# A change to a kernel

A Trainium2 kernel in Tile. Each change is traced through the code before it is run; then its result is given, and at the end why.

## The inputs

From the reference program:

~~~python
D_MODEL = 1024
BATCH = 1
SEQ = 1024
DEPTH = 2
GRID_W = 64
CTX_LEN = 256
N_HEADS = 8
N_KV_HEADS = 2
HEAD_DIM = D_MODEL // N_HEADS
Q_PER_KV = N_HEADS // N_KV_HEADS
ROPE_THETA = 10000.0
Q_BLOCK = 128
CONV_WIDTH = D_MODEL // 2
CONV_TAPS = 3
SGU_WIDTH = D_MODEL // 2
SGU_GROUPS = 8
SGU_GROUP_DIM = SGU_WIDTH // SGU_GROUPS
CHUNK = 128
MIX_IN = 3 * CONV_WIDTH + 2 * SGU_WIDTH
MIX_OUT = CONV_WIDTH + SGU_WIDTH
FFN_HIDDEN = -(-8 * D_MODEL // (3 * 256)) * 256
ALPHA = (2.0 * DEPTH) ** 0.25
BETA = (8.0 * DEPTH) ** -0.25
N_EVEN = (DEPTH + 1) // 2
N_ODD = DEPTH // 2
LN_EPS = 1e-5
RMS_EPS = 1e-6
kernel_name = "hybrid_conv_sgu_gqa_prefix_deepnorm"
_drawn_inputs = setup_inputs
def setup_inputs(seed: int = 0) -> dict:
    key = jax.random.key(seed)
    ks = jax.random.split(key, 21)
    f32 = jnp.float32
    nrm = lambda k, shape, s: jax.random.normal(k, shape, f32) * s
    D = D_MODEL
    return {
        "x": nrm(ks[0], (BATCH, SEQ, D), 1.0),
        "c": nrm(ks[1], (BATCH, D), 1.0),
        "ctx": nrm(ks[2], (BATCH, CTX_LEN, D), 1.0),
        "c_ctx": nrm(ks[3], (D,), 1.0),
        "ada_w": nrm(ks[4], (DEPTH, D, 6 * D), 0.5 * D ** -0.5),
        "ada_b": nrm(ks[5], (DEPTH, 6 * D), 0.01),
        "ln_g": 1.0 + nrm(ks[6], (DEPTH, 2, D), 0.05),
        "ln_b": nrm(ks[7], (DEPTH, 2, D), 0.01),
        "ffn_w_in": nrm(ks[8], (DEPTH, D, 2 * FFN_HIDDEN), D ** -0.5),
        "ffn_w_out": nrm(ks[9], (DEPTH, FFN_HIDDEN, D), BETA * FFN_HIDDEN ** -0.5),
        "mix_w_in": nrm(ks[10], (N_EVEN, D, MIX_IN), D ** -0.5),
        "conv_w": nrm(ks[11], (N_EVEN, CONV_TAPS, CONV_WIDTH), CONV_TAPS ** -0.5),
        "sgu_ln_g": 1.0 + nrm(ks[12], (N_EVEN, SGU_WIDTH), 0.05),
        "sgu_ln_b": nrm(ks[13], (N_EVEN, SGU_WIDTH), 0.01),
        "sgu_w": nrm(ks[14], (N_EVEN, SGU_GROUPS, CHUNK, CHUNK), CHUNK ** -0.5),
        "sgu_b": 1.0 + nrm(ks[15], (N_EVEN, SGU_GROUPS, CHUNK), 0.01),
        "mix_w_out": nrm(ks[16], (N_EVEN, MIX_OUT, D), BETA * MIX_OUT ** -0.5),
        "attn_w_qkv": nrm(ks[17], (N_ODD, D, (N_HEADS + 2 * N_KV_HEADS) * HEAD_DIM), D ** -0.5),
        "q_norm_g": 1.0 + nrm(ks[18], (N_ODD, HEAD_DIM), 0.05),
        "k_norm_g": 1.0 + nrm(ks[19], (N_ODD, HEAD_DIM), 0.05),
        "attn_w_out": nrm(ks[20], (N_ODD, N_HEADS * HEAD_DIM, D), BETA * (N_HEADS * HEAD_DIM) ** -0.5),
    }
def setup_inputs(seed=0):
    import zlib
    import numpy as np
    out = dict(_drawn_inputs(seed))
    spreads = {}
    factors = {'ctx': 8.0,
     'c_ctx': 8.0,
     'ada_b': 8.0,
     'ln_b': 2.796,
     'sgu_ln_g': 8.0,
     'sgu_ln_b': 8.0,
     'sgu_b': 8.0,
     'q_norm_g': 8.0,
     'k_norm_g': 8.0}
    for name, (base, spread) in spreads.items():
        noise = np.random.default_rng([zlib.crc32(name.encode()), seed]).standard_normal(out[name].shape)
        drawn = base * np.exp(spread * noise) if base else spread * noise
        out[name] = __import__('jax').numpy.asarray(drawn.astype(out[name].dtype))
    for name, factor in factors.items():
        out[name] = (out[name] * factor).astype(out[name].dtype)
    return out
~~~

## The kernel

This version passes the check below.

~~~python
from contextlib import ExitStack
import concourse.bass as bass
import concourse.tile as tile
from concourse import mybir
from concourse.masks import make_identity
from concourse._compat import with_exitstack
F32 = mybir.dt.float32
F32R = mybir.dt.float32r
AF = mybir.ActivationFunctionType
ALU = mybir.AluOpType
AX = mybir.AxisListType
P = 128
D = 1024
KD = 8
SEQ = 1024
CTX = 256
HID = 2816
NJ = 22
ALPHA = 4.0 ** 0.25
LN_EPS = 1e-5
RMS_EPS = 1e-6
SCALE = 128.0 ** -0.5
@with_exitstack
def hybrid_kernel(ctx: ExitStack, tc: tile.TileContext, A, out):
    nc = tc.nc
    PS = bass.MemoryType.PSUM
    NU = 61
    LASTK = 3
    CF = False
    ENG = [nc.gpsimd]
    const = ctx.enter_context(tc.tile_pool(name="const", bufs=1))
    small = ctx.enter_context(tc.tile_pool(name="small", bufs=2))
    tp = ctx.enter_context(tc.tile_pool(name="tp", bufs=3))
    up = ctx.enter_context(tc.tile_pool(name="up", bufs=NU))
    dp = ctx.enter_context(tc.tile_pool(name="dp", bufs=1, space=bass.MemoryType.DRAM))
    bpA = tc.tile_pool(name="bpA", bufs=3)
    bp = bpA.__enter__()
    wpA = tc.tile_pool(name="wpA", bufs=4)
    wp = wpA.__enter__()
    def U(shape, dt):
        return up.tile(shape, dt, tag="u", name="u")
    def T():
        return tp.tile([P, 512], F32, tag="tt", name="tt", bufs=3)
    def M2(shape):
        return tp.tile(shape, F32, tag="m2", name="m2", bufs=5)
    def after(inst, deps):
        for d in deps:
            tc.add_manual_dep(
                inst.ins, d.ins.name,
                mybir.DependencyInfo(mybir.DependencyClass.NoSync, mybir.DependencyReason.DATA),
                reason="phase order")
    ident = const.tile([P, P], F32, name="ident")
    make_identity(nc, ident)
    mhalf = const.tile([P, 4], F32, name="mhalf")
    nc.vector.memset(mhalf, -0.5)
    cc = const.tile([P, KD, 2], F32, name="cc")
    nc.sync.dma_start(out=cc, in_=A["cc"])
    sc = const.tile([P, KD, 2], F32, name="sc")
    nc.scalar.activation(sc, cc, AF.Silu)
    mrow = dp.tile([2, 2, 6, D], F32, name="mrow")
    def prep(src, gate=None, lo_eng=None):
        wf = wp.tile([P, 1024], F32, tag="wf", name="wf", bufs=4)
        nc.sync.dma_start(out=wf, in_=src)
        if gate is not None:
            nc.vector.tensor_tensor(out=wf, in0=wf, in1=gate, op=ALU.mult)
        hi = wp.tile([P, 1024], F32R, tag="hi", name="hi", bufs=4)
        nc.scalar.copy(hi, wf)
        lo = wp.tile([P, 1024], F32R, tag="lo", name="lo", bufs=4)
        (lo_eng or nc.vector).tensor_tensor(out=lo, in0=wf, in1=hi.bitcast(F32), op=ALU.subtract)
        return hi, lo
    def mm3(ps, s, m, first, last):
        nc.tensor.matmul(ps, s[0], m[0], start=first, stop=False)
        nc.tensor.matmul(ps, s[0], m[1], start=False, stop=False)
        return nc.tensor.matmul(ps, s[1], m[0], start=False, stop=last)
    def bg_ada():
        todo = [(0, 2, (0, 1)), (0, 3, (0, 1)), (0, 4, (0, 1)), (0, 5, (0, 1)),
                (1, 0, (0, 1)), (1, 1, (0, 1)), (1, 2, (0,)), (1, 3, (0,)), (1, 4, (0,)), (1, 5, (0,))]
        for l, ch, vecs in todo:
            for hf in range(2):
                c0 = ch * D + hf * 512
                ac = bp.tile([P, 2, 512], F32, tag="big", name="ac")
                i1 = nc.gpsimd.memset(ac, 0.0)
                if "start" in marks:
                    after(i1, [marks["start"]])
                for v in vecs:
                    nc.sync.dma_start(out=ac[0:1, v, :], in_=A["ada_b"][l:l + 1, c0:c0 + 512])
                for kp in range(4):
                    aw = bp.tile([P, 2, 512], F32, tag="big", name="aw")
                    i1 = nc.sync.dma_start(
                        out=aw, in_=A["ada_w"][l, kp * 256:(kp + 1) * 256, c0:c0 + 512].rearrange("(a p) n -> p a n", p=P))
                    if "start" in marks:
                        after(i1, [marks["start"]])
                    for a in range(2):
                        for v in vecs:
                            nc.vector.scalar_tensor_tensor(
                                out=ac[:, v, :], in0=aw[:, a, :], scalar=sc[:, kp * 2 + a, v:v + 1],
                                in1=ac[:, v, :], op0=ALU.mult, op1=ALU.add)
                    yield
                rd = bp.tile([P, 2, 512], F32, tag="big", name="rd")
                for v in vecs:
                    nc.gpsimd.partition_all_reduce(rd[:, v, :], ac[:, v, :], P, bass.bass_isa.ReduceOp.add)
                    nc.sync.dma_start(out=mrow[v:v + 1, l, ch, hf * 512:(hf + 1) * 512], in_=rd[0:1, v, :])
                yield
                marks.pop("start", None)
            done.add((l, ch))
        while True:
            yield
    marks = {}
    done = set()
    bg = bg_ada()
    def need(l, ch):
        while (l, ch) not in done:
            next(bg)
    def step(n=1):
        for _ in range(n):
            next(bg)
    def cols(v, l, ch):
        need(l, ch)
        t = const.tile([P, KD], F32, name=f"col{v}{l}{ch}")
        nc.sync.dma_start(out=t, in_=mrow[v, l, ch].rearrange("(k p) -> p k", p=P))
        return t
    def mod_cols(v, l, sub, ln):
        sh, s1 = cols(v, l, 3 * sub), cols(v, l, 3 * sub + 1)
        g, b = lnc[:, ln[0], ln[1], 0, :], lnc[:, ln[0], ln[1], 1, :]
        s = const.tile([P, KD], F32, name=f"ms{v}{l}{sub}")
        o = const.tile([P, KD], F32, name=f"mo{v}{l}{sub}")
        nc.vector.tensor_scalar(out=s1, in0=s1, scalar1=1.0, scalar2=None, op0=ALU.add)
        nc.vector.tensor_tensor(out=s, in0=s1, in1=g, op=ALU.mult)
        nc.vector.tensor_tensor(out=o, in0=s1, in1=b, op=ALU.mult)
        nc.vector.tensor_tensor(out=o, in0=o, in1=sh, op=ALU.add)
        return s, o
    def gate_bc(v, l, ch):
        need(l, ch)
        t = tp.tile([P, D], F32, tag="gate", name="gate", bufs=1)
        nc.sync.dma_start(out=t, in_=mrow[v:v + 1, l, ch, :].partition_broadcast(P))
        return t
    def split_mod(src, s, o, hi, lo, f_act=False):
        n = hi.shape[-1]
        nc.scalar.activation(hi, src, AF.Identity, bias=o, scale=s)
        f = T()
        if f_act:
            nc.scalar.activation(f[:, :n], src, AF.Identity, bias=o, scale=s)
        else:
            nc.vector.tensor_scalar(out=f[:, :n], in0=src, scalar1=s, scalar2=o, op0=ALU.mult, op1=ALU.add)
        return nc.vector.tensor_tensor(out=lo, in0=f[:, :n], in1=hi.bitcast(F32), op=ALU.subtract)
    def split(src, hi, lo):
        nc.scalar.copy(hi, src)
        return nc.vector.tensor_tensor(out=lo, in0=src, in1=hi.bitcast(F32), op=ALU.subtract)
    def ln_norm(a, act=False):
        st = small.tile([P, 2, 6], F32, tag="st", name="st")
        for h in range(2):
            nc.vector.bn_stats(out=st[:, h, :], in_=a[h])
        mv = small.tile([P, 2], F32, tag="mv", name="mv")
        nc.vector.bn_aggr(out=mv, in_=st)
        ve = small.tile([P, 1], F32, tag="ve", name="ve")
        nc.vector.tensor_scalar(out=ve, in0=mv[:, 1:2], scalar1=LN_EPS, scalar2=None, op0=ALU.add)
        rs = small.tile([P, 1], F32, tag="rs", name="rs")
        marks["pow"] = nc.gpsimd.tensor_tensor(out=rs, in0=ve, in1=mhalf[:, 0:1], op=ALU.pow)
        if act:
            nb = small.tile([P, 1], F32, tag="nb", name="nb")
            nc.vector.tensor_scalar(out=nb, in0=mv[:, 0:1], scalar1=rs[:, 0:1], scalar2=-1.0, op0=ALU.mult, op1=ALU.mult)
        for h in range(2):
            if act:
                nc.scalar.activation(a[h], a[h], AF.Identity, bias=nb, scale=rs[:, 0:1])
            else:
                nc.vector.tensor_scalar(out=a[h], in0=a[h], scalar1=mv[:, 0:1], scalar2=rs[:, 0:1],
                                        op0=ALU.subtract, op1=ALU.mult)
    def ln_row(nm, l, i, h, scale=True):
        t = M2([P, 512])
        nc.sync.dma_start(out=t, in_=A[nm][l, i:i + 1, h * 512:(h + 1) * 512].partition_broadcast(P))
        if scale:
            nc.gpsimd.tensor_scalar(out=t, in0=t, scalar1=ALPHA, scalar2=1.0, op0=ALU.mult, op1=ALU.mult)
        return t
    def resid(tiles, l, i, engs, then=None):
        for h in range(2):
            g, b = ln_row("ln_g", l, i, h), ln_row("ln_b", l, i, h)
            for t, a in enumerate(tiles):
                eng = engs[t % len(engs)]
                i1 = eng.tensor_tensor(out=a[h], in0=a[h], in1=g, op=ALU.mult)
                eng.tensor_tensor(out=a[h], in0=a[h], in1=b, op=ALU.add)
                if eng is nc.gpsimd:
                    after(i1, [marks["pow"]])
                if then is not None:
                    then(t, h)
    deferred = []
    def run_deferred():
        while deferred:
            deferred.pop(0)()
    def ln_mod(pp, acc, so):
        n = len(acc) * P
        res = []
        for k in range(KD):
            ps = pp.tile([P, 512], F32, tag="tr", name="tr", bufs=2)
            for i, a in enumerate(acc):
                nc.tensor.transpose(ps[:, i * P:(i + 1) * P], a[k // 4][:, (k % 4) * P:(k % 4 + 1) * P], ident)
            if n == 512:
                hi, lo = U([P, 512], F32R), U([P, 512], F32R)
            else:
                t = U([P, 2, n], F32R)
                hi, lo = t[:, 0, :], t[:, 1, :]
            split_mod(ps[:, :n], so[0][:, k:k + 1], so[1][:, k:k + 1], hi, lo, True)
            res.append((hi, lo))
        return res
    def out_block(pp, acts, ws, acc, groups, xres=None, xscale=1.0):
        K = len(ws)
        for g in groups:
            nt = acts[g][0][0].shape[-1] // P
            for i in range(nt):
                t = g * 4 + i
                if xres is not None:
                    acc[t] = [U([P, 512], F32), U([P, 512], F32)]
                for h in range(2):
                    ps = pp.tile([P, 512], F32, tag="mm", name="mm", bufs=6)
                    for k in range(K):
                        a = acts[g][k]
                        mm3(ps, (a[0][:, i * P:(i + 1) * P], a[1][:, i * P:(i + 1) * P]),
                            (ws[k][0][:, h * 512:(h + 1) * 512], ws[k][1][:, h * 512:(h + 1) * 512]),
                            k == 0, k == K - 1)
                    if xres is not None:
                        xr = M2([P, 512])
                        nc.sync.dma_start(out=xr, in_=xres[t * P:(t + 1) * P, h * 512:(h + 1) * 512])
                        nc.vector.scalar_tensor_tensor(out=acc[t][h], in0=xr, scalar=xscale, in1=ps,
                                                       op0=ALU.mult, op1=ALU.add)
                    else:
                        nc.vector.tensor_tensor(out=acc[t][h], in0=acc[t][h], in1=ps, op=ALU.add)
    def in_tile(pp, w, hT, g):
        ps = pp.tile([P, 512], F32, tag="mm", name="mm", bufs=6)
        n = hT[g][0][0].shape[-1]
        for k in range(KD):
            sl = slice(k * P, (k + 1) * P)
            mm3(ps[:, :n], (w[0][:, sl], w[1][:, sl]), hT[g][k], k == 0, k == KD - 1)
        return ps[:, :n]
    def act_pair(n):
        if n == 512:
            return U([P, 512], F32R), U([P, 512], F32R)
        t = U([P, 2, n], F32R)
        return t[:, 0, :], t[:, 1, :]
    def mixer(pp, hT, v, xsrc, acc, wv=None, hook=None):
        groups = list(range(len(hT)))
        n = hT[0][0][0].shape[-1]
        T_ = n * len(groups)
        nt = T_ // P
        wv = wv or [prep(A["w_v"][i]) for i in range(4)]
        vn = []
        pvs = {}
        if v == 0:
            pvs = {t: pp.tile([P, 512], F32, tag="mm", name="mm", bufs=6) for t in range(4)}
            for k in range(KD):
                ks = slice((k % 2) * 512, (k % 2) * 512 + 512)
                hk, w = hT[0][k], wv[k // 2]
                for t in range(4):
                    mm3(pvs[t], (hk[0][:, t * P:t * P + P], hk[1][:, t * P:t * P + P]), (w[0][:, ks], w[1][:, ks]),
                        k == 0, k == KD - 1)
        for t in range(nt):
            ps = pvs.get(t)
            if ps is None:
                ps = pp.tile([P, 512], F32, tag="mm", name="mm", bufs=6)
                g, c = divmod(t * P, n)
                for k in range(KD):
                    a, w = hT[g][k], wv[k // 2]
                    ks = slice((k % 2) * 512, (k % 2) * 512 + 512)
                    mm3(ps, (a[0][:, c:c + P], a[1][:, c:c + P]), (w[0][:, ks], w[1][:, ks]), k == 0, k == KD - 1)
            y = U([P, 512], F32)
            nc.scalar.activation(y, ps, AF.Gelu)
            st = small.tile([P, 6], F32, tag="st1", name="st1")
            nc.vector.bn_stats(out=st, in_=y)
            mv = small.tile([P, 2], F32, tag="mv", name="mv")
            nc.vector.bn_aggr(out=mv, in_=st)
            ve = small.tile([P, 1], F32, tag="ve", name="ve")
            nc.vector.tensor_scalar(out=ve, in0=mv[:, 1:2], scalar1=LN_EPS, scalar2=None, op0=ALU.add)
            rs = small.tile([P, 1], F32, tag="rs", name="rs")
            marks["pow"] = nc.gpsimd.tensor_tensor(out=rs, in0=ve, in1=mhalf[:, 0:1], op=ALU.pow)
            nc.vector.tensor_scalar(out=y, in0=y, scalar1=mv[:, 0:1], scalar2=rs[:, 0:1], op0=ALU.subtract, op1=ALU.mult)
            vn.append(y)
            step(3 if v == 0 and t >= 4 else 0)
        run_deferred()
        last = None
        npg = n // P
        acts = {g: [] for g in groups}
        def sgu(m):
            w = prep(A["w_m"][12 + m])
            wb = M2([P, 3, P])
            nc.sync.dma_start(out=wb[:, 0:2, :], in_=A["sgu_wT"][:, 2 * m:2 * m + 2, :])
            for q in range(2):
                nc.sync.dma_start(out=wb[q * 64:(q + 1) * 64, 2, :],
                                  in_=A["sgu_bias"][2 * m + q:2 * m + q + 1, :].partition_broadcast(64))
            pr = pp.tile([P, 512], F32, tag="tr", name="tr", bufs=2)
            for q in range(2):
                nc.tensor.matmul(pr[q * 64:(q + 1) * 64, 0:P], ones, wb[:, q, :], start=True, stop=True)
            nc.vector.scalar_tensor_tensor(out=wb[:, 2, :], in0=pr[:, 0:P], scalar=sgb[:, 4 + m:5 + m], in1=wb[:, 2, :],
                                           op0=ALU.mult, op1=ALU.add)
            for g in groups:
                ps = in_tile(pp, w, hT, g)
                gu = T()
                nc.scalar.activation(gu[:, :n], ps, AF.Gelu)
                pg = pp.tile([P, 512], F32, tag="tr", name="tr", bufs=2)
                for c in range(npg):
                    for q in range(2):
                        nc.tensor.matmul(pg[q * 64:(q + 1) * 64, c * P:(c + 1) * P],
                                         vn[g * npg + c][:, (2 * m + q) * 64:(2 * m + q + 1) * 64],
                                         wb[:, q, :], start=True, stop=True)
                y = T()
                nc.vector.scalar_tensor_tensor(out=y[:, :n].rearrange("p (c x) -> p c x", x=P),
                                               in0=pg[:, :n].rearrange("p (c x) -> p c x", x=P),
                                               scalar=sgb[:, m:m + 1],
                                               in1=wb[:, 2:3, :].to_broadcast([P, npg, P]),
                                               op0=ALU.mult, op1=ALU.add)
                nc.vector.tensor_tensor(out=y[:, :n], in0=y[:, :n], in1=gu[:, :n], op=ALU.mult)
                hi, lo = act_pair(n)
                split(y[:, :n], hi, lo)
                acts[g].append((hi, lo))
        def conv(m):
            wc = prep(A["w_m"][4 + m])
            wh = prep(A["w_m"][8 + m])
            wb = prep(A["w_m"][m])
            z = bp.tile([P, SEQ + 2], F32, tag="big", name="z")
            nc.vector.memset(z[:, 0:1], 0.0)
            nc.vector.memset(z[:, T_ + 1:T_ + 2], 0.0)
            for g in groups:
                pc = in_tile(pp, wc, hT, g)
                gc = T()
                nc.scalar.copy(gc[:, :n], pc)
                ph = in_tile(pp, wh, hT, g)
                nc.vector.tensor_tensor(out=z[:, 1 + g * n:1 + g * n + n], in0=ph, in1=gc[:, :n], op=ALU.mult)
            for g in groups:
                pb = in_tile(pp, wb, hT, g)
                t = T()
                tn = t[:, :n]
                nc.vector.tensor_scalar(out=tn, in0=z[:, 1 + g * n:1 + g * n + n], scalar1=cw[:, m, 1:2],
                                        scalar2=None, op0=ALU.mult)
                nc.vector.scalar_tensor_tensor(out=tn, in0=z[:, g * n:g * n + n], scalar=cw[:, m, 0:1], in1=tn,
                                               op0=ALU.mult, op1=ALU.add)
                nc.vector.scalar_tensor_tensor(out=tn, in0=z[:, 2 + g * n:2 + g * n + n], scalar=cw[:, m, 2:3], in1=tn,
                                               op0=ALU.mult, op1=ALU.add)
                nc.vector.tensor_tensor(out=tn, in0=pb, in1=tn, op=ALU.mult)
                hi, lo = act_pair(n)
                ins = split(tn, hi, lo)
                acts[g].append((hi, lo))
            return ins
        gate = [None]
        def flush(ks, first):
            nonlocal acts
            if gate[0] is None:
                gate[0] = gate_bc(v, 0, 2)
            ws = [prep(A["w_mo"][k], gate[0]) for k in ks]
            out_block(pp, acts, ws, acc, groups, xsrc if first else None, ALPHA)
            acts = {g: [] for g in groups}
        n_st = 2 if v == 0 else 0
        order = [(sgu, m, 4 + m) for m in range(4)] + [(conv, m, m) for m in range(4)]
        if v == 1 and CF:
            order = order[4:] + order[:4]
        cuts = [4, 5, 8] if LASTK < 4 else [4, 8]
        ks, first = [], True
        for i, (f, m, k) in enumerate(order):
            last = f(m)
            step(n_st)
            ks.append(k)
            if i == 7 and hook is not None:
                hook(last)
            if i + 1 in cuts:
                flush(ks, first)
                ks, first = [], False
        return last
    def ffn(pp, l, hT, v, acc, nb=2, steps=0, hook=None):
        groups = list(range(len(hT)))
        n = hT[0][0][0].shape[-1]
        gate = gate_bc(v, l, 5)
        def block_in(b):
            acts = {g: [] for g in groups}
            wg = [(prep(A["ffn_in"][l, j]), prep(A["ffn_in"][l, NJ + j])) for j in range(b * nb, b * nb + nb)]
            for g in groups:
                for w in wg:
                    pg = in_tile(pp, w[0], hT, g)
                    sg = T()
                    nc.scalar.activation(sg[:, :n], pg, AF.Silu)
                    pu = in_tile(pp, w[1], hT, g)
                    nc.vector.tensor_tensor(out=sg[:, :n], in0=pu, in1=sg[:, :n], op=ALU.mult)
                    hi, lo = act_pair(n)
                    marks["in"] = split(sg[:, :n], hi, lo)
                    acts[g].append((hi, lo))
            return acts
        pend = {g: [] for g in groups}
        j0 = 0
        def out(n):
            nonlocal pend, j0
            ws = [prep(A["ffn_out"][l, j0 + q], gate) for q in range(n)]
            out_block(pp, {g: pend[g][:n] for g in groups}, ws, acc, groups)
            pend = {g: pend[g][n:] for g in groups}
            j0 += n
        nblk = NJ // nb
        for b in range(nblk):
            cur = block_in(b)
            run_deferred()
            if b == nblk - 1:
                out(2 * nb - LASTK)
            elif b > 0:
                out(nb)
            pend = {g: pend[g] + cur[g] for g in groups}
            step(steps)
        if hook is not None:
            hook()
        out(LASTK)
    ppA = tc.tile_pool(name="ppA", bufs=1, space=PS)
    pp = ppA.__enter__()
    lnc = const.tile([P, 2, 2, 2, KD], F32, name="lnc")
    cw = const.tile([P, 4, 3], F32, name="cw")
    sgb = const.tile([P, 8], F32, name="sgb")
    ones = const.tile([P, 64], F32, name="ones")
    nc.vector.memset(ones, 1.0)
    bcol = const.tile([P, 2, KD], F32, name="bcol")
    wv = []
    m0s = const.tile([P, 2, KD, 2], F32, name="m0s")
    hT = [[], []]
    xf = {}
    for k in range(KD):
        prow = pp.tile([P, 512], F32, tag="mm", name="mm", bufs=6)
        pcol = pp.tile([P, 512], F32, tag="tr", name="tr", bufs=2)
        for ch in range(2):
            aw = wp.tile([P, KD, P], F32, tag="wf", name="wf", bufs=4)
            nc.sync.dma_start(out=aw, in_=A["ada_w"][0, :, ch * D + k * P:ch * D + (k + 1) * P].rearrange(
                "(a p) n -> p a n", p=P))
            for a in range(KD):
                nc.tensor.matmul(prow[0:2, ch * P:(ch + 1) * P], sc[:, a, :], aw[:, a, :], start=a == 0, stop=a == KD - 1)
        if k == 0:
            nc.sync.dma_start(out=bcol, in_=A["ada_b0"])
        xf[k] = U([P, 512], F32)
        nc.sync.dma_start(out=xf[k], in_=A["xT"][k, :, 0:512])
        rw = M2([P, 2 * P])
        nc.vector.tensor_copy(out=rw[0:2, :], in_=prow[0:2, 0:2 * P])
        for ch in range(2):
            nc.tensor.transpose(pcol[:, ch * 2:ch * 2 + 2], rw[0:2, ch * P:(ch + 1) * P], ident[0:2, 0:2])
            nc.vector.tensor_scalar(out=m0s[:, ch, k, :], in0=pcol[:, ch * 2:ch * 2 + 2], scalar1=bcol[:, ch, k:k + 1],
                                    scalar2=float(ch), op0=ALU.add, op1=ALU.add)
        hi, lo = U([P, 512], F32R), U([P, 512], F32R)
        split_mod(xf[k], m0s[:, 1, k, 0:1], m0s[:, 0, k, 0:1], hi, lo)
        hT[0].append((hi, lo))
        if k % 2 == 0:
            wv.append(prep(A["w_v"][k // 2]))
        if k == 1:
            nc.sync.dma_start(out=lnc, in_=A["lnc"])
            nc.sync.dma_start(out=cw, in_=A["convw"])
            nc.sync.dma_start(out=sgb, in_=A["sgu_gb"])
    for k in range(KD):
        xf = U([P, 512], F32)
        nc.sync.dma_start(out=xf, in_=A["xT"][k, :, 512:1024])
        hi, lo = U([P, 512], F32R), U([P, 512], F32R)
        marks["start"] = split_mod(xf, m0s[:, 1, k, 0:1], m0s[:, 0, k, 0:1], hi, lo)
        hT[1].append((hi, lo))
    hc = [[]]
    def ctx_start(last):
        for q in range(2):
            xf = wp.tile([P, 1024], F32, tag="wf", name="wf", bufs=4)
            nc.sync.dma_start(out=xf.rearrange("p (k n) -> p k n", n=CTX),
                              in_=A["cxT"][q * 4:(q + 1) * 4].rearrange("k p n -> p k n"))
            for kk in range(4):
                k = q * 4 + kk
                hi, lo = act_pair(CTX)
                src = xf[:, kk * CTX:(kk + 1) * CTX]
                i1 = nc.scalar.activation(hi, src, AF.Identity, bias=m0s[:, 0, k, 1:2], scale=m0s[:, 1, k, 1:2])
                f = T()
                i2 = nc.vector.tensor_scalar(out=f[:, :CTX], in0=src, scalar1=m0s[:, 1, k, 1:2], scalar2=m0s[:, 0, k, 1:2],
                                             op0=ALU.mult, op1=ALU.add)
                nc.vector.tensor_tensor(out=lo, in0=f[:, :CTX], in1=hi.bitcast(F32), op=ALU.subtract)
                after(i1, [last])
                after(i2, [last])
                hc[0].append((hi, lo))
    acc = {}
    last = mixer(pp, hT, 0, A["x"], acc, wv, ctx_start)
    so = mod_cols(0, 0, 1, (0, 0))
    hT = []
    for g in range(2):
        for t in range(4 * g, 4 * g + 4):
            ln_norm(acc[t])
        hT.append(ln_mod(pp, [acc[t] for t in range(4 * g, 4 * g + 4)], so))
    accl = [acc[t] for t in range(8)]
    deferred.append(lambda: resid(accl, 0, 0, ENG))
    accc = {}
    mixer(pp, hc, 1, A["cx"], accc)
    xn_d = dp.tile([CTX, D], F32, name="xn_d")
    for t in range(2):
        ln_norm(accc[t])
        for h in range(2):
            nc.sync.dma_start(out=xn_d[t * P:(t + 1) * P, h * 512:(h + 1) * 512], in_=accc[t][h])
    hcf = []
    def ctx_ffn_start():
        so = mod_cols(1, 0, 1, (0, 0))
        accc.clear()
        for t in range(2):
            accc[t] = [U([P, 512], F32), U([P, 512], F32)]
            for h in range(2):
                i1 = nc.sync.dma_start(out=accc[t][h], in_=xn_d[t * P:(t + 1) * P, h * 512:(h + 1) * 512])
                after(i1, [marks["in"]])
        hcf.append(ln_mod(pp, [accc[0], accc[1]], so))
        resid([accc[0], accc[1]], 0, 0, [nc.vector])
    ffn(pp, 0, hT, 0, acc, steps=7, hook=ctx_ffn_start)
    so = mod_cols(0, 1, 0, (0, 1))
    xr_d = dp.tile([SEQ, D], F32, name="xr_d")
    hT = []
    for g in range(2):
        for t in range(4 * g, 4 * g + 4):
            ln_norm(acc[t])
        hT.append(ln_mod(pp, [acc[t] for t in range(4 * g, 4 * g + 4)], so))
    accl2 = [acc[t] for t in range(8)]
    deferred.append(lambda: resid(accl2, 0, 1, ENG, lambda t, h: nc.sync.dma_start(
        out=xr_d[t * P:(t + 1) * P, h * 512:(h + 1) * 512], in_=accl2[t][h])))
    hc = hcf
    ffn(pp, 0, hc, 1, accc)
    so = mod_cols(1, 1, 0, (0, 1))
    for t in range(2):
        ln_norm(accc[t])
    hc = [ln_mod(pp, [accc[0], accc[1]], so)]
    gqk = M2([P, 4, P])
    nc.sync.dma_start(out=gqk.rearrange("p a b -> p (a b)"), in_=A["gqk"].partition_broadcast(P))
    def tables(w, g):
        C, S = U([P, 4, P], F32), U([P, 4, P], F32)
        nc.sync.dma_start(out=C, in_=A["cosT"][:, 4 * g:4 * g + 4, :])
        nc.sync.dma_start(out=S, in_=A["sinT"][:, 4 * g:4 * g + 4, :])
        nc.gpsimd.tensor_tensor(out=C, in0=C, in1=gqk[:, 2 * w:2 * w + 1, :].to_broadcast([P, 4, P]), op=ALU.mult)
        nc.gpsimd.tensor_tensor(out=S, in0=S, in1=gqk[:, 2 * w + 1:2 * w + 2, :].to_broadcast([P, 4, P]), op=ALU.mult)
        return C, S
    def rms_rope(ps, nh, tab, i, g_only=None):
        n = nh * P
        sq = T()
        nc.scalar.activation(sq[:, :n], ps, AF.Square)
        ms = small.tile([P, 4], F32, tag="ms", name="ms")
        nc.vector.tensor_reduce(out=ms[:, :nh], in_=sq[:, :n].rearrange("p (h d) -> p h d", d=P), axis=AX.X, op=ALU.add)
        nc.vector.tensor_scalar(out=ms[:, :nh], in0=ms[:, :nh], scalar1=1.0 / P, scalar2=RMS_EPS, op0=ALU.mult, op1=ALU.add)
        rs = small.tile([P, 4], F32, tag="rs4", name="rs4")
        nc.gpsimd.tensor_tensor(out=rs[:, :nh], in0=ms[:, :nh], in1=mhalf[:, :nh], op=ALU.pow)
        o = T()
        ov = o[:, :n].rearrange("p (h d) -> p h d", d=P)
        pv = ps.rearrange("p (h d) -> p h d", d=P)
        if g_only is None:
            C, S = tab
            nc.vector.tensor_tensor(out=ov, in0=pv, in1=C[:, i:i + 1, :].to_broadcast([P, nh, P]), op=ALU.mult)
            s2 = sq[:, :n].rearrange("p (h a b c) -> p h a b c", a=2, b=2, c=32)
            p2 = ps.rearrange("p (h a b c) -> p h a b c", a=2, b=2, c=32)
            S2 = S[:, i, :].rearrange("p (a b c) -> p a b c", a=2, b=2, c=32)
            for b in range(2):
                for a in range(2):
                    nc.vector.tensor_tensor(out=s2[:, :, a, b, :], in0=p2[:, :, a, 1 - b, :],
                                            in1=S2[:, a:a + 1, b, :].to_broadcast([P, nh, 32]), op=ALU.mult)
            nc.gpsimd.tensor_tensor(out=ov, in0=ov, in1=sq[:, :n].rearrange("p (h d) -> p h d", d=P), op=ALU.add)
        else:
            nc.vector.tensor_tensor(out=ov, in0=pv, in1=g_only.to_broadcast([P, nh, P]), op=ALU.mult)
        nc.vector.tensor_tensor(out=ov, in0=ov, in1=rs[:, :nh].unsqueeze(2).to_broadcast([P, nh, P]), op=ALU.mult)
        return o
    def tok_mm(hTg, c, w):
        ps = pp.tile([P, 512], F32, tag="mm", name="mm", bufs=6)
        for k in range(KD):
            a, ww = hTg[k], w[k // 2]
            ks = slice((k % 2) * 512, (k % 2) * 512 + 512)
            mm3(ps, (a[0][:, c:c + P], a[1][:, c:c + P]), (ww[0][:, ks], ww[1][:, ks]), k == 0, k == KD - 1)
        return ps
    q_d = dp.tile([8, 2, 2, P, 512], F32, name="q_d")
    qT = {}
    qtab = [tables(0, 0), tables(0, 1)]
    for half in range(2):
        wq = [prep(A["wq"][half, i]) for i in range(4)]
        for t in range(8):
            g, i = divmod(t, 4)
            ps = tok_mm(hT[g], i * P, wq)
            q = rms_rope(ps, 4, qtab[g], i)
            tr = pp.tile([P, 512], F32, tag="tr", name="tr", bufs=2)
            for h in range(4):
                nc.tensor.transpose(tr[:, h * P:(h + 1) * P], q[:, h * P:(h + 1) * P], ident)
            hi, lo = U([P, 512], F32R), U([P, 512], F32R)
            split(tr, hi, lo)
            if g == 0:
                qT[t, half] = (hi, lo)
            else:
                nc.sync.dma_start(out=q_d[t, half, 0], in_=hi.bitcast(F32))
                nc.sync.dma_start(out=q_d[t, half, 1], in_=lo.bitcast(F32))
    wkv = [prep(A["wkv"][i]) for i in range(4)]
    kT, V = {}, []
    def kv_tile(hTg, c, tab, i):
        ps = tok_mm(hTg, c, wkv)
        k = rms_rope(ps[:, 0:256], 2, tab, i, None if tab is not None else gqk[:, 2:3, :])
        v = U([P, 2, 256], F32R)
        split(ps[:, 256:512], v[:, 0, :], v[:, 1, :])
        return k, v
    Vc = []
    ktr = [pp.tile([P, 512], F32, tag="tr", name="tr", bufs=2) for _ in range(2)]
    for t in range(2):
        k, v = kv_tile(hc[0], t * P, None, 0)
        Vc.append(v)
        for kv in range(2):
            nc.tensor.transpose(ktr[kv][:, t * P:(t + 1) * P], k[:, kv * P:(kv + 1) * P], ident)
    for kv in range(2):
        c = U([P, 2, 256], F32R)
        split(ktr[kv][:, 0:256], c[:, 0, :], c[:, 1, :])
        kT[kv, 2] = (c[:, 0, :], c[:, 1, :])
    for g in range(2):
        ktab = tables(1, g)
        ktr = [pp.tile([P, 512], F32, tag="tr", name="tr", bufs=2) for _ in range(2)]
        for i in range(4):
            k, v = kv_tile(hT[g], i * P, ktab, i)
            V.append(v)
            for kv in range(2):
                nc.tensor.transpose(ktr[kv][:, i * P:(i + 1) * P], k[:, kv * P:(kv + 1) * P], ident)
        for kv in range(2):
            hi, lo = U([P, 512], F32R), U([P, 512], F32R)
            split(ktr[kv], hi, lo)
            kT[kv, g] = (hi, lo)
    V += Vc
    ppA.__exit__(None, None, None)
    wpA.__exit__(None, None, None)
    bpA.__exit__(None, None, None)
    NK = 10
    ppB = tc.tile_pool(name="ppB", bufs=1, space=PS, reuse_waits="tile")
    pa = ppB.__enter__()
    apB = tc.tile_pool(name="apB", bufs=8, reuse_waits="tile")
    ap = apB.__enter__()
    oT = {}
    units = [(t, kv, p) for t in range(8) for kv in range(2) for p in range(2)]
    NB = NK // 2
    st = {}
    norm = []
    def load_q(n):
        t, kv, p = units[n]
        if t >= 4 and p == 0:
            qT[t, kv] = (U([P, 512], F32R), U([P, 512], F32R))
            for x in range(2):
                i1 = nc.sync.dma_start(out=qT[t, kv][x].bitcast(F32), in_=q_d[t, kv, x])
                after(i1, [norm[2 * (n - 6)]])
    def score_a(n, h):
        t, kv, p = units[n]
        q = [x[:, (2 * p + h) * P:(2 * p + h + 1) * P] for x in qT[t, kv]]
        pt = ap.tile([P, 1280], F32, tag="pt", name="pt")
        sa = pa.tile([P, 1024], F32, tag="sa", name="sa", bufs=2)
        sb = pa.tile([P, 512], F32, tag="tr", name="tr", bufs=4)
        mm3(sb[:, 0:256], q, kT[kv, 2], True, True)
        nc.scalar.copy(pt[:, 1024:1280], sb[:, 0:256])
        mm3(sa[:, 0:512], q, kT[kv, 0], True, True)
        st[n, h] = (pt, sa, q)
    def score_b(n, h):
        t, kv, p = units[n]
        pt, sa, q = st[n, h]
        mm3(sa[:, 512:1024], q, kT[kv, 1], True, True)
        mx = small.tile([P, 2], F32, tag="mx", name="mx", bufs=4)
        nc.vector.tensor_reduce(out=mx[:, 1:2], in_=pt[:, 1024:1280], axis=AX.X, op=ALU.max)
        nc.vector.tensor_reduce(out=mx[:, 0:1], in_=sa, axis=AX.X, op=ALU.max)
        nm = small.tile([P, 1], F32, tag="nm", name="nm", bufs=4)
        nc.vector.tensor_scalar(out=nm, in0=mx[:, 0:1], scalar1=mx[:, 1:2], scalar2=-SCALE, op0=ALU.max, op1=ALU.mult)
        ss = small.tile([P, 2], F32, tag="ss", name="ss", bufs=4)
        nc.scalar.activation(pt[:, 0:1024], sa, AF.Exp, bias=nm, scale=SCALE, accum_out=ss[:, 0:1])
        nc.scalar.activation(pt[:, 1024:1280], pt[:, 1024:1280], AF.Exp, bias=nm, scale=SCALE, accum_out=ss[:, 1:2])
        st[n, h] = (pt, ss)
    def score_c(n, h):
        pt, ss = st[n, h]
        rc = small.tile([P, 1], F32, tag="rc", name="rc", bufs=4)
        nc.vector.tensor_tensor(out=rc, in0=ss[:, 0:1], in1=ss[:, 1:2], op=ALU.add)
        nc.vector.reciprocal(out=rc, in_=rc)
        norm.append(nc.gpsimd.tensor_scalar(out=pt, in0=pt, scalar1=rc, scalar2=1.0, op0=ALU.mult, op1=ALU.mult))
    def trans(n, k2):
        tr = pa.tile([P, 512], F32, tag="tr", name="tr", bufs=4)
        for kk in range(2):
            for h in range(2):
                nc.tensor.transpose(tr[:, kk * 256 + h * P:kk * 256 + (h + 1) * P],
                                    st[n, h][0][:, (k2 * 2 + kk) * P:(k2 * 2 + kk + 1) * P], ident)
        ph, pl = ap.tile([P, 512], F32R, tag="ph", name="ph", bufs=NPH), U([P, 512], F32R)
        split(tr, ph, pl)
        st[n, "p", k2] = (ph, pl)
    def pv(n, k2):
        t, kv, p = units[n]
        if k2 == 0:
            st[n, "o"] = pa.tile([P, 512], F32, tag="tr", name="tr", bufs=4)
        po = st[n, "o"]
        ph, pl = st.pop((n, "p", k2))
        for kk in range(2):
            kt = k2 * 2 + kk
            v = V[kt]
            cs = slice(kv * P, (kv + 1) * P)
            ms = slice(kk * 256, (kk + 1) * 256)
            mm3(po[:, 0:256], (v[:, 0, cs], v[:, 1, cs]), (ph[:, ms], pl[:, ms]), kt == 0, kt == NK - 1)
        if k2 == NB - 1:
            if p == 0:
                oT[t, kv] = (U([P, 512], F32R), U([P, 512], F32R))
            hi, lo = (x[:, p * 256:(p + 1) * 256] for x in oT[t, kv])
            split(po[:, 0:256], hi, lo)
    LOOK, LAG = 2, 1
    NPH = 8
    N = len(units)
    def score_piece(n, i):
        if not 0 <= n < N:
            return
        if i == 0:
            load_q(n)
            score_a(n, 0)
        elif i == 1:
            score_b(n, 0)
        elif i == 2:
            score_a(n, 1)
        elif i == 3:
            score_b(n, 1)
            score_c(n, 0)
        elif i == 4:
            score_c(n, 1)
    for n in range(LOOK):
        for i in range(5):
            score_piece(n, i)
    for b in range(N * NB + LAG):
        n, k2 = divmod(b, NB)
        if n < N:
            trans(n, k2)
        score_piece(n + LOOK, k2)
        if b >= LAG:
            pv(*divmod(b - LAG, NB))
    ppB.__exit__(None, None, None)
    apB.__exit__(None, None, None)
    ppC = tc.tile_pool(name="ppC", bufs=1, space=PS, reuse_waits="tile")
    pp = ppC.__enter__()
    wpC = tc.tile_pool(name="wpC", bufs=4, reuse_waits="tile")
    wp = wpC.__enter__()
    gate = gate_bc(0, 1, 2)
    acc = {}
    for kv in range(2):
        ws = [prep(A["wo"][kv * 4 + h], gate) for h in range(4)]
        for t in range(8):
            a = [[x[:, h * P:(h + 1) * P] for x in oT[t, kv]] for h in range(4)]
            if kv == 0:
                acc[t] = [U([P, 512], F32), U([P, 512], F32)]
            for h in range(2):
                ps = pp.tile([P, 512], F32, tag="mm", name="mm", bufs=6)
                for k in range(4):
                    mm3(ps, a[k], (ws[k][0][:, h * 512:(h + 1) * 512], ws[k][1][:, h * 512:(h + 1) * 512]), k == 0, k == 3)
                if kv == 0:
                    xr = M2([P, 512])
                    nc.sync.dma_start(out=xr, in_=xr_d[t * P:(t + 1) * P, h * 512:(h + 1) * 512])
                    nc.vector.tensor_tensor(out=acc[t][h], in0=xr, in1=ps, op=ALU.add)
                else:
                    nc.vector.tensor_tensor(out=acc[t][h], in0=acc[t][h], in1=ps, op=ALU.add)
    so = mod_cols(0, 1, 1, (1, 0))
    hT = []
    for g in range(2):
        for t in range(4 * g, 4 * g + 4):
            ln_norm(acc[t])
        hT.append(ln_mod(pp, [acc[t] for t in range(4 * g, 4 * g + 4)], so))
    accl3 = [acc[t] for t in range(8)]
    deferred.append(lambda: resid(accl3, 1, 0, ENG))
    ffn(pp, 1, hT, 0, acc)
    rows = [ln_row(nm, 1, 1, h, scale=False) for nm in ("ln_g", "ln_b") for h in range(2)]
    for t in range(8):
        ln_norm(acc[t], act=True)
        for h in range(2):
            nc.vector.tensor_tensor(out=acc[t][h], in0=acc[t][h], in1=rows[h], op=ALU.mult)
            eng = nc.vector if t == 7 and h == 1 else nc.gpsimd
            eng.tensor_tensor(out=acc[t][h], in0=acc[t][h], in1=rows[2 + h], op=ALU.add)
            nc.sync.dma_start(out=out[t * P:(t + 1) * P, h * 512:(h + 1) * 512], in_=acc[t][h])
    ppC.__exit__(None, None, None)
    wpC.__exit__(None, None, None)
def _layouts(i):
    import numpy as np
    f = lambda a: np.ascontiguousarray(a)
    a = {k: np.asarray(v) for k, v in i.items()}
    x, cx = a["x"][0], a["ctx"][0]
    r = {}
    r["x"], r["cx"] = f(x), f(cx)
    r["xT"] = f(x.T).reshape(KD, P, SEQ)
    r["cxT"] = f(cx.T).reshape(KD, P, CTX)
    r["cc"] = f(np.stack([a["c"][0].reshape(KD, P).T, a["c_ctx"].reshape(KD, P).T], axis=-1))
    r["ada_w"], r["ada_b"] = f(a["ada_w"]), f(a["ada_b"])
    r["ada_b0"] = f(a["ada_b"][0, :2 * D].reshape(2, KD, P).transpose(2, 0, 1))
    r["ln_g"], r["ln_b"] = f(a["ln_g"]), f(a["ln_b"])
    cl = lambda z: z.reshape(2, 2, KD, P).transpose(3, 0, 1, 2)
    r["lnc"] = f(np.stack([cl(a["ln_g"]), cl(a["ln_b"])], axis=3))
    mt = lambda w: f(w.reshape(KD, P, -1, P).transpose(2, 1, 0, 3)).reshape(-1, P, KD * P)
    pairs = lambda w: f(w.reshape(4, 2, P, 512).transpose(0, 2, 1, 3)).reshape(4, P, 1024)
    w = a["mix_w_in"][0]
    r["w_m"] = mt(w[:, :2048])
    r["w_v"] = pairs(w[:, 2048:])
    r["convw"] = f(a["conv_w"][0].reshape(3, 4, P).transpose(2, 1, 0))
    r["sgu_gb"] = f(np.concatenate([a["sgu_ln_g"][0].reshape(4, P).T, a["sgu_ln_b"][0].reshape(4, P).T], axis=1))
    r["sgu_wT"] = f(a["sgu_w"][0].transpose(2, 0, 1))
    r["sgu_bias"] = f(a["sgu_b"][0])
    r["w_mo"] = f(a["mix_w_out"][0]).reshape(KD, P, D)
    r["ffn_in"] = f(np.stack([mt(a["ffn_w_in"][l]) for l in range(2)]))
    r["ffn_out"] = f(a["ffn_w_out"]).reshape(2, NJ, P, D)
    qkv = a["attn_w_qkv"][0]
    r["wq"] = f(np.stack([pairs(qkv[:, h * 512:(h + 1) * 512]) for h in range(2)]))
    r["wkv"] = pairs(qkv[:, 1024:])
    r["wo"] = f(a["attn_w_out"][0]).reshape(KD, P, D)
    sw = lambda g: g.reshape(2, 2, 32)[:, ::-1, :].reshape(P)
    qg, kg = a["q_norm_g"][0], a["k_norm_g"][0]
    r["gqk"] = f(np.concatenate([qg, sw(qg), kg, sw(kg)])).reshape(1, 4 * P)
    n = np.arange(SEQ)
    inv = 10000.0 ** (-np.arange(32, dtype=np.float64) / 32)
    inv = inv.astype(np.float32)
    ar = ((n // 64).astype(np.float32)[:, None] * inv).astype(np.float64)
    ac = ((n % 64).astype(np.float32)[:, None] * inv).astype(np.float64)
    cos = np.concatenate([np.cos(ar), np.cos(ar), np.cos(ac), np.cos(ac)], axis=1).astype(np.float32)
    sin = np.concatenate([-np.sin(ar), np.sin(ar), -np.sin(ac), np.sin(ac)], axis=1).astype(np.float32)
    tk = lambda z: f(z.reshape(8, P, P).transpose(1, 0, 2))
    r["cosT"], r["sinT"] = tk(cos), tk(sin)
    return r
def kernel(**inputs):
    import concourse.bacc as _bacc
    from concourse.bass_utils import run_bass_kernel_spmd as _run
    arrays = _layouts(inputs)
    nc = _bacc.Bacc("TRN2", target_bir_lowering=False, num_devices=1)
    aps = {n: nc.dram_tensor(f"in_{n}", v.shape, mybir.dt.from_np(v.dtype), kind="ExternalInput").ap()
           for n, v in arrays.items()}
    out = nc.dram_tensor("out_0", (SEQ, D), F32, kind="ExternalOutput").ap()
    with tile.TileContext(nc, schedule_with_timeline_sim=True) as tc:
        hybrid_kernel(tc, aps, out)
    r = _run(nc, [{f"in_{n}": v for n, v in arrays.items()}], core_ids=[0])
    return r.results[0]["out_0"].reshape(1, SEQ, D)
~~~

## The check

Each version is built for the chip and then run in the instruction-level simulator with its race detector on. The run must end, and the outputs must be finite and agree with the reference within bounds. A version can fail by a data race, a semaphore race, a deadlock, NaN or inf, wrong values, a read of memory that it has not written, or a refusal by the build. The simulator fills memory that was never written with NaN and refuses most reads of bytes that still belong to an earlier tile. Tile gives a tile its slot at its first write; tiles of one tag take their slots in the order in which the code first writes them, while other ready work may be reordered; a deadlock over slots is found when the kernel is built. The race detector takes semaphore waits and drains, with what follows from them, as order. Queue order serves between TensorE's matmuls and transposes, except in the row-tile case below; on another engine it does not order a compute instruction's write after an earlier compute instruction's read, whatever the distance. It also counts as data races, when nothing orders them, two engines on one PSUM bank and 32-partition quadrant, reads included; two matmuls from different row tiles of one tiling mode into one bank and quadrant; and two Pool instructions in which different Q7 cores both read or both write the same 16 partitions, the cores being counted from each operand's start partition. A wait on an engine's compute instruction covers its earlier compute instructions. Most reads of SBUF or PSUM bytes last written under another tensor's name are refused, padding included.

## Change 1, to the kernel above

~~~diff
--- before.py
+++ after.py
@@ -24,7 +24,7 @@
 def hybrid_kernel(ctx: ExitStack, tc: tile.TileContext, A, out):
     nc = tc.nc
     PS = bass.MemoryType.PSUM
-    NU = 61
+    NU = 59
     LASTK = 3
     CF = False
     ENG = [nc.gpsimd]
@@ -40,7 +40,7 @@
     def U(shape, dt):
         return up.tile(shape, dt, tag="u", name="u")
     def T():
-        return tp.tile([P, 512], F32, tag="tt", name="tt", bufs=3)
+        return tp.tile([P, 512], F32, tag="tt", name="tt", bufs=5)
     def M2(shape):
         return tp.tile(shape, F32, tag="m2", name="m2", bufs=5)
     def after(inst, deps):
~~~

### Trace

1. Hunks.
   - Hunk 1 cuts `NU` from 61 to 59. This is `bufs` of pool `up`, whose only tag is `"u"`, with 2 KiB slots.
   - Hunk 2 raises tag `"tt"` in pool `tp` from 3 to 5 slots of 2 KiB.
   - No PSUM tag, shape, index or semaphore is written differently.

2. Space. Does the pool growth overflow SBUF? `up` loses 2 × 2048 = 4096 bytes per partition and `tp` gains 2 × 2048 = 4096. The total is unchanged, so nothing new can be refused for space.

3. Tag `"tt"`. More slots only allow more lookahead. Each `T()` result is written before it is read, and two extra buffers remove waits without changing who writes what. Closed.

4. Tag `"u"`, latent mixer (`v == 0`).
   - `hT` is 2 groups × 8 k × (hi, lo) = 32 and `vn` is 8, making 40. Four `sgu` calls add 4 × 2 × 2 = 16, making 56.
   - At the first flush `vn` is gone: 48, plus 8 for `acc` of group 0, is 56. Group 0's 8 acts then leave and 8 more `acc` tiles come: 56 again.
   - After that 32 + 16 = 48 remain. `conv(0)` reaches 52 and is flushed. `conv(1)` and `conv(2)` reach 56. In `conv(3)` the last `pb = in_tile(pp, wb, hT, g)` on group 0 frees 16 tiles before that group's split.
   - The peak is 56, under 59. Closed.

5. Tag `"u"`, entry to the context mixer.
   - `acc` holds 16, needed again by `resid` and the FFN's `out_block`.
   - The new `hT` from `ln_mod` holds 32, read by every `block_in` of the later `ffn(pp, 0, hT, 0, ...)`.
   - `hc` holds 8, one `[P, 2, 256]` tile per k from `act_pair(CTX)`, read up to the last `conv`.
   - The base is 56. `vn` adds `nt` = 256/128 = 2, making 58.

6. `sgu` with n = 256 adds one tile per m.
   - m=0 takes slot 59. m=1 asks for a sixtieth.
   - Can something be released first? `vn` is last read by the `pg` matmuls of m=3. Those need no `"u"` slot: `y` of m=1 and m=2 wait in `"tt"`, and m=3 needs `gu` and `y`, so four of the five `"tt"` slots suffice. `"tr"`, `"m2"` and the weight tags turn over.
   - With that reordering `vn` leaves: 56 + m0, m1, m2 = 59.

7. The m=3 split, `hi, lo = act_pair(n)`, now needs a sixtieth slot. What could free one?
   - The sgu acts are freed by the flush, `mm3(ps, (a[0]..., k == 0, k == K - 1)`, whose k=3 matmuls read the m=3 act itself. The m0 to m2 acts do have all their readers at k=0..2, over t=0,1 and h=0,1. Those four `ps` tiles fit in the six of `"mm"`, so these matmuls can run ahead if the scheduler opens all four groups.

8. Step 7 shows a possible release, so the deadlock is not yet proved on every order.
   - If the matmuls are kept in code order, t=0, h=0 runs k=0,1,2 and then waits at k=3 for the m=3 act. The act waits for a slot, and the slot waits for the t=1 matmuls behind it. That is a cycle.
   - If ready matmuls are hoisted past the blocked one, three slots return and m=3 proceeds.

9. Resolve against 61.
   - The old count is 56 + 2 + 3 = 61 at m=2, exactly full. `vn` leaves at m=3, giving 60 before the flush.
   - `acc[0][0]` makes 61. `acc[0][1]` waits, but the t=1 matmuls need only PSUM (four of six `"mm"`), so acts drain in plain code order.
   - So 61 is enough without hoisting inside an accumulation group, while 59 is not.

10. The later convs at 59.
    - After the flush: 56 + 4 for `accc` = 60, already one over 59. The fourth `accc` tile must wait for an `hc` tile, and these are last read in `conv(3)`.
    - Before that comes the flush of `conv(0)`, whose act is also a `"u"` tile, queued behind the fourth `accc` tile. Its first matmul into each `ps` needs that act, and the `"mm"` tiles of `conv(1)` to `conv(3)` are first written after those.
    - `hc` therefore cannot be freed, `accc` cannot be freed before the context's norm, and `acc` and `hT` wait on the FFN, whose `"u"` tiles come later still. This closes a cycle on every order.

11. At 61 the same point holds 60, plus the `conv(0)` act = 61, then the flush frees it. `conv(1)` takes 61, and `conv(2)` waits only for the `pb` matmuls of `conv(3)`, which need no `"u"` slot. That agrees with the passing constant.

12. Forecast. Space is neutral and the extra `"tt"` slots are harmless. The context mixer needs 60 simultaneous `"u"` tiles for 16 + 32 + 8 + 4, none releasable without a later `"u"` tile. The build should report a slot deadlock there, possibly already at the m=3 split.

Verdict before the run: it deadlocks (chance of passing: 4 in 100).

### Result

The version deadlocked.

~~~text
DeadlockException: Deadlock detected!
Tile u_3470 (needed by I-3502, InstTensorScalarPtr from kernel.py::222) is waiting for a slot of tag 'u' (without tag= or offset=, a tile's tag is its name) of pool 'up' (bufs=59); all of that tag's slots are held by u_1327, u_1328, u_1361, u_1362, u_1395, u_1396, u_1429, u_1430, u_1463, u_1464, u_1497, u_1498, u_1531, u_1532, u_1565, u_1566, u_2523, u_2528, u_2533, u_2538, u_2545, u_2550, u_2555, u_2560, u_2842, u_2843, u_2853, u_2854, u_2864, u_2865, u_2875, u_2876, u_2886, u_2887, u_2897, u_2898, u_2908, u_2909, u_2919, u_2920, u_2974, u_2975, u_2985, u_2986, u_2996, u_2997, u_3007, u_3008, [cut]
Tile hi_3746 (needed by I-3747, InstTensorCopy from kernel.py::67) is waiting for a slot of tag 'hi' (without tag= or offset=, a tile's tag is its name) of pool 'wpA' (bufs=4); all of that tag's slots are held by hi_3613, hi_3639, hi_3645, hi_3651.
Tile z_3869 (needed by I-3870, InstMemset from kernel.py::317) is waiting for a slot of tag 'big' of pool 'bpA' (bufs=3); all of that tag's slots are held by ac_2775, z_3655, z_3762.
Tile wf_3857 (needed by I-3858, InstDMACopy from kernel.py::63) is waiting for a slot of tag 'wf' (without tag= or offset=, a tile's tag is its name) of pool 'wpA' (bufs=4); all of that tag's slots are held by wf_3744, wf_3750, wf_3756, wf_3851.
Tile m2_9265 (needed by I-9266, InstDMACopy from kernel.py::170) is waiting for a slot of tag 'm2' (without tag= or offset=, a tile's tag is its name) of pool 'tp' (bufs=5); all of that tag's slots are held by m2_3500, m2_8635, m2_8638, m2_8645, m2_8648.
If the tiles on a line above must be live at the same time, raise bufs= for their tag or give some of them another tag.
  line 804, in kernel: with tile.TileContext(nc, schedule_with_timeline_sim=True) as tc:
~~~

## Why change 1 failed

Another version passed the same check. Against the failing version (the hunks that bear on the fault; 6 others are left out):

~~~diff
--- before.py
+++ after.py
@@ -24,8 +24,9 @@
 def hybrid_kernel(ctx: ExitStack, tc: tile.TileContext, A, out):
     nc = tc.nc
     PS = bass.MemoryType.PSUM
-    NU = 59
+    NU = 61
     LASTK = 3
+    LV = 1
     CF = False
     ENG = [nc.gpsimd]
     const = ctx.enter_context(tc.tile_pool(name="const", bufs=1))
~~~

Rule, from the check's text and the message: a `"u"` tile takes its slot at its first write, in code order within the tag. `I-3502` is, by the id spacing, the last `scalar_tensor_tensor(out=acc[t][h], in0=xr, ...)` of the context mixer's first flush: its `xr` is `m2_3500`, and counting back from `z_3655` puts the start of `conv(0)` at 3503. So `u_3470` is the fourth `accc` tile (t=1, h=1).

Its 59 slots are held by 16 `acc` (`u_1327` to `u_1566`), 8 `hc` (`u_2523` to `u_2560`), 32 from `ln_mod` (from `u_2842`, list cut) and, by this count, the three earlier `accc` tiles.

`hc` is last read by `in_tile(pp, wb, hT, g)` of `conv(3)`. Before that, the `conv(0)` act must be written, and it is queued behind `u_3470`; its flush stays stuck and holds `hi_3613`, so `hi_3746`, `z_3869` and `wf_3857` wait in turn. `acc` and the 32 are needed by the later FFN.

In the passing kernel `NU = 61` covered 60 tiles plus one act. The repair's `NU = 61` restores that, a cure; the printed hunk does not show what the repair does with `"tt"`.

On a chip. The build stops while the instructions are being ordered, so no program exists and nothing reaches a chip.

The trace in hindsight. Step 10 decided it: "the fourth `accc` tile must wait for an `hc` tile", and 16 + 32 + 8 + 4 = 60 against 59. The message's blocked tile matches this, the ids placing it at t=1, h=1. Steps 7 and 8 left open whether the m=3 split already deadlocks; the result settles that it does not, since `u_3470` comes later in tag order and was the one waiting, so the m=3 act had its slot. Step 8 left open whether ready matmuls are hoisted past the blocked one.

To carry over. When `bufs` of a shared tag is cut, count the tiles live at each phase, including those carried over for later phases, and check whether every holder's last reader lies behind a write that needs a slot of the same tag.
